# A change to a kernel

A Trainium2 kernel in Tile. Each change is traced through the code before it is run; then its result is given, and at the end why.

## The inputs

From the reference program:

~~~python
D_MODEL = 1024
BATCH = 1
SEQ = 1024
DEPTH = 1
MLA_HEADS = 8
MLA_Q_LORA = 384
MLA_KV_LORA = 256
MLA_NOPE = 64
MLA_ROPE = 32
MLA_V = 64
MLA_W = MLA_HEADS * MLA_V
ROPE_THETA = 10000.0
Q_BLOCK = 128
MLSTM_HEADS = 4
MLSTM_DH = 128
MLSTM_W = MLSTM_HEADS * MLSTM_DH
MLSTM_CHUNK = 64
CONV_WIDTH = 5
D_FF = 4 * D_MODEL
NORM_EPS = 1e-6
IN_SPLITS = (MLA_Q_LORA, MLA_KV_LORA, MLA_ROPE, MLSTM_W, MLSTM_W, MLSTM_W, MLSTM_W, 4 * MLSTM_HEADS, D_MODEL, D_MODEL)
IN_COLS = MLA_Q_LORA + MLA_KV_LORA + MLA_ROPE + 4 * MLSTM_W + 4 * MLSTM_HEADS + 2 * D_MODEL
kernel_name = "hybrid_mla_mlstm_gated_block"
_drawn_inputs = setup_inputs
def setup_inputs(seed: int = 0) -> dict:
    key = jax.random.key(seed)
    ks = jax.random.split(key, 24)
    def nrm(k, shape, fan_in):
        return jax.random.normal(k, shape, jnp.float32) * (fan_in ** -0.5)
    def gain(k, shape):
        return 1.0 + 0.02 * jax.random.normal(k, shape, jnp.float32)
    x = jax.random.normal(ks[0], (BATCH, SEQ, D_MODEL), jnp.float32)
    offset = jax.random.randint(ks[1], (BATCH, 1), 0, 1024, dtype=jnp.int32)
    positions = jnp.arange(SEQ, dtype=jnp.int32)[None, :] + offset
    fgate_base = jnp.linspace(3.0, 6.0, MLSTM_HEADS, dtype=jnp.float32)
    return {
        "x": x,
        "positions": positions,
        "norm_mix_g": gain(ks[2], (DEPTH, D_MODEL)),
        "w_in": nrm(ks[3], (DEPTH, D_MODEL, IN_COLS), D_MODEL),
        "mla_q_norm_g": gain(ks[4], (DEPTH, MLA_Q_LORA)),
        "mla_w_uq": nrm(ks[5], (DEPTH, MLA_Q_LORA, MLA_HEADS * (MLA_NOPE + MLA_ROPE)), MLA_Q_LORA),
        "mla_kv_norm_g": gain(ks[6], (DEPTH, MLA_KV_LORA)),
        "mla_w_ukv": nrm(ks[7], (DEPTH, MLA_KV_LORA, MLA_HEADS * (MLA_NOPE + MLA_V)), MLA_KV_LORA),
        "mlstm_conv_w": nrm(ks[8], (DEPTH, CONV_WIDTH, 1, 2 * MLSTM_W), CONV_WIDTH),
        "mlstm_conv_b": 0.02 * jax.random.normal(ks[9], (DEPTH, 2 * MLSTM_W), jnp.float32),
        "mlstm_igate_b": 0.1 * jax.random.normal(ks[10], (DEPTH, 2, MLSTM_HEADS), jnp.float32),
        "mlstm_fgate_b": fgate_base + 0.1 * jax.random.normal(ks[11], (DEPTH, 2, MLSTM_HEADS), jnp.float32),
        "mlstm_out_norm_g": gain(ks[12], (DEPTH, MLSTM_W)),
        "w_branch_mla": nrm(ks[13], (DEPTH, MLA_W, D_MODEL), MLA_W),
        "w_branch_mlstm": nrm(ks[14], (DEPTH, MLSTM_W, D_MODEL), MLSTM_W),
        "w_out": nrm(ks[15], (DEPTH, D_MODEL, D_MODEL), D_MODEL),
        "norm_mlp_g": gain(ks[16], (DEPTH, D_MODEL)),
        "w_mlp_up": nrm(ks[17], (DEPTH, D_MODEL, D_FF), D_MODEL),
        "w_mlp_down": nrm(ks[18], (DEPTH, D_FF, D_MODEL), D_FF),
        "norm_final_g": gain(ks[19], (D_MODEL,)),
    }
def setup_inputs(seed=0):
    import zlib
    import numpy as np
    out = dict(_drawn_inputs(seed))
    spreads = {}
    factors = {'norm_mix_g': 5.039,
     'mla_q_norm_g': 8.0,
     'mla_kv_norm_g': 8.0,
     'mlstm_conv_b': 64.0,
     'mlstm_igate_b': 64.0,
     'mlstm_out_norm_g': 37.321,
     'norm_mlp_g': 8.96,
     'norm_final_g': 8.171}
    for name, (base, spread) in spreads.items():
        noise = np.random.default_rng([zlib.crc32(name.encode()), seed]).standard_normal(out[name].shape)
        drawn = base * np.exp(spread * noise) if base else spread * noise
        out[name] = __import__('jax').numpy.asarray(drawn.astype(out[name].dtype))
    for name, factor in factors.items():
        out[name] = (out[name] * factor).astype(out[name].dtype)
    return out
~~~

## The kernel

This version passes the check below. Parts that the changes do not touch are left out, as marked.

~~~python
import math
from contextlib import ExitStack
import numpy as np
import concourse.bass as bass
import concourse.tile as tile
from concourse import mybir
from concourse.masks import make_identity
from concourse._compat import with_exitstack
F32 = mybir.dt.float32
F32R = mybir.dt.float32r
I32 = mybir.dt.int32
AF = mybir.ActivationFunctionType
ALU = mybir.AluOpType
AX = mybir.AxisListType
PSUM = bass.MemoryType.PSUM
P = 128
S = 1024
D = 1024
NT = S // P
KT = D // P
EPS = 1e-6
QL, KVL, ROPE, NOPE, VD = 384, 256, 32, 64, 64
MH = 8
LH, DH = 4, 128
DFF = 4096
IN_COLS = 4784
OFF_CQ, OFF_CKV, OFF_MQ, OFF_MK, OFF_MV, OFF_MO, OFF_MG, OFF_GA, OFF_GB = (
    0, 384, 672, 1184, 1696, 2208, 2720, 2736, 3760)
SCALE = (NOPE + ROPE) ** -0.5
CSC = 0.25 * DH ** -0.5
NEG = -1.0e30
VW = DH + 2
@with_exitstack
def kernel_body(ctx: ExitStack, tc: tile.TileContext, x, positions, norm_mix_g, w_in, mla_q_norm_g,
# ... lines 35 to 39 left out
    const = ctx.enter_context(tc.tile_pool(name="const", bufs=1))
    sm = ctx.enter_context(tc.tile_pool(name="small", bufs=4))
    sl = ctx.enter_context(tc.tile_pool(name="slots", bufs=NSLOT))
    wp = ctx.enter_context(tc.tile_pool(name="wp", bufs=NWR))
    dr = ctx.enter_context(tc.tile_pool(name="dr", bufs=16, space=bass.MemoryType.DRAM))
    psa = ctx.enter_context(tc.tile_pool(name="psa", bufs=2, space=PSUM))
    psb = ctx.enter_context(tc.tile_pool(name="psb", bufs=4, space=PSUM))
    ctx.enter_context(nc.allow_non_contiguous_dma(reason="weight column blocks"))
    cnt = [0]
    def nm(p):
        cnt[0] += 1
        return f"{p}{cnt[0]}"
    def slot(shape, dt=F32, p="s"):
        return sl.tile(shape, dt, tag="s", name=nm(p))
    def small(shape, dt=F32, tag="m", bufs=4):
        return sm.tile(shape, dt, tag=tag, name=nm("m"), bufs=bufs)
    def bankA(p="a"):
        return psa.tile([P, 1024], F32, tag="A", name=nm(p))
    def bankB(p="b"):
        return psb.tile([P, 512], F32, tag="B", name=nm(p))
    def dump(name, ap, dst):
        if name in dbg:
            nc.sync.dma_start(out=dst(dbg[name]), in_=ap)
    def split(h, l, src, scale=None, eng=None):
        if scale is None:
            nc.scalar.copy(out=h, in_=src)
            (eng or nc.vector).tensor_tensor(out=l, in0=src, in1=h.bitcast(F32), op=ALU.subtract)
        else:
            nc.scalar.activation(out=h, in_=src, func=AF.Copy, scale=scale)
            nc.vector.scalar_tensor_tensor(out=l, in0=src, scalar=scale, in1=h.bitcast(F32),
                                           op0=ALU.mult, op1=ALU.subtract)
    class Stream:
        def __init__(self, ahead=2, eng=None):
            self.eng = eng or nc.vector
            self.plan, self.where, self.done, self.pos, self.ahead = [], {}, {}, 0, ahead
            self.raw = []
        def add(self, key, w, cols, K):
            N = sum(n for _, n in cols)
            per = max(1, 1024 // N)
            for k0 in range(0, K // P, per):
                kn = min(per, K // P - k0)
                self.plan.append((key, [w[k0 * P:(k0 + kn) * P, c:c + n] for c, n in cols], kn, N))
            self.where[key] = len(self.plan)
        def load(self, upto):
            for i in range(self.pos + len(self.raw), min(len(self.plan), upto)):
                ky, segs, kn, N = self.plan[i]
                raw = wp.tile([P, kn, N], F32, tag="wr", name=nm("wr"))
                o = 0
                for ap in segs:
                    n = ap.shape[-1]
                    nc.sync.dma_start(out=raw[:, :, o:o + n], in_=ap.rearrange("(k p) n -> p k n", p=P))
                    o += n
                self.raw.append(raw)
        def fetch(self, upto):
            while self.pos < min(len(self.plan), upto):
                self.load(self.pos + 1)
                raw = self.raw.pop(0)
                ky, segs, kn, N = self.plan[self.pos]
                self.pos += 1
                h = slot([P, kn, N], F32R, "wh")
                l = slot([P, kn, N], F32R, "wl")
                split(h, l, raw, eng=self.eng)
                self.done.setdefault(ky, []).extend((h[:, k, :], l[:, k, :]) for k in range(kn))
        def get(self, key):
            self.fetch(self.where[key] + self.ahead)
            return self.done.pop(key)
    def urgent(g, off):
        while True:
            with tc.high_priority(offset=off):
                try:
                    c = next(g)
                except StopIteration:
                    return
            yield c
    def woven(*gs):
        gs = [[g, float(tot), 0.0] for g, tot in gs]
        while gs:
            e = min(gs, key=lambda e: e[2] / e[1])
            try:
                c = next(e[0])
                e[2] += c
                yield c
            except StopIteration:
                gs.remove(e)
    clock, later_on = [0.0], []
    def defer(delay, fn):
        later_on.append((clock[0] + delay, fn))
        later_on.sort(key=lambda e: e[0])
    def settle(upto=None):
        while later_on and (upto is None or later_on[0][0] <= upto):
            later_on.pop(0)[1]()
    def weave(*gs):
        for c in woven(*gs):
            clock[0] += c
            settle(clock[0])
    def seq(*gs):
        for g in gs:
            yield from g
    class Tr:
        def __init__(self, kt):
            self.kt = kt
            self.h = [[None] * ((kt + 1) // 2) for _ in range(2)]
            self.l = [[None] * ((kt + 1) // 2) for _ in range(2)]
        def alloc(self, half, j):
            if 2 * j + 1 < self.kt:
                self.h[half][j] = slot([P, 2, 512], F32R, "th")
                self.l[half][j] = slot([P, 2, 512], F32R, "tl")
            elif half == 0:
                h, l = slot([P, 2, 512], F32R, "th"), slot([P, 2, 512], F32R, "tl")
                for i in range(2):
                    self.h[i][j], self.l[i][j] = h[:, i:i + 1, :], l[:, i:i + 1, :]
        def whole(self, half, k):
            return self.h[half][k // 2][:, k % 2, :], self.l[half][k // 2][:, k % 2, :]
        def tile(self, t, k):
            c = slice((t % 4) * P, (t % 4 + 1) * P)
            h, l = self.whole(t // 4, k)
            return h[:, c], l[:, c]
    def nat_mm(ps, tr, t, wts, extra=()):
        n = len(wts)
        for k in range(n):
            xh, xl = tr.tile(t, k)
            wh, wl = wts[k]
            nc.tensor.matmul(out=ps, lhsT=xh, rhs=wh, start=(k == 0), stop=False)
            nc.tensor.matmul(out=ps, lhsT=xh, rhs=wl, start=False, stop=False)
            nc.tensor.matmul(out=ps, lhsT=xl, rhs=wh, start=False, stop=(k == n - 1))
    def tr_mm_halves(ps, tr, wts):
        n = tr.kt
        for half in range(2):
            o = ps[:, half * 512:(half + 1) * 512]
            for k in range(n):
                xh, xl = tr.whole(half, k)
                nc.tensor.matmul(out=o, lhsT=wts[k][0], rhs=xh, start=(k == 0), stop=False)
                nc.tensor.matmul(out=o, lhsT=wts[k][0], rhs=xl, start=False, stop=False)
                nc.tensor.matmul(out=o, lhsT=wts[k][1], rhs=xh, start=False, stop=(k == n - 1))
                yield 0.65
    def tr_mm(ps, tr, wts):
        n = tr.kt
        for k in range(n):
            for half in range(2):
                xh, xl = tr.whole(half, k)
                o = ps[:, half * 512:(half + 1) * 512]
                nc.tensor.matmul(out=o, lhsT=wts[k][0], rhs=xh, start=(k == 0), stop=False)
                nc.tensor.matmul(out=o, lhsT=wts[k][0], rhs=xl, start=False, stop=False)
            for half in range(2):
                xh, _ = tr.whole(half, k)
                o = ps[:, half * 512:(half + 1) * 512]
                nc.tensor.matmul(out=o, lhsT=wts[k][1], rhs=xh, start=False, stop=(k == n - 1))
            yield 1.3
    wi = w_in[0]
    HD = NOPE + ROPE
    GROUPS = ((0, 1, 2), (3, 4, 5), (6, 7))
    FC = 2
    w_ml, w_ga, w_la, w_at, w_mg, w_ff = Stream(2), Stream(1), Stream(3), Stream(0), Stream(), Stream()
    for h in range(LH):
        cols = [(OFF_MV + h * DH, DH), (OFF_MO + h * DH, DH)]
        if h == 0:
            w_ml.add(("vo", h), wi, cols + [(OFF_MG, 16)], D)
        for i, off in enumerate((OFF_MQ, OFF_MK)):
            w_ml.add(("qk", h, i), wi, [(off + h * DH, DH)], D)
        if h > 0:
            w_ml.add(("vo", h), wi, cols, D)
    for m in range(8):
        w_ga.add(("ga", m), wi, [(OFF_GA + m * P, P)], D)
    for m in range(8):
        w_ga.add(("gb", m), wi, [(OFF_GB + m * P, P)], D)
        w_ga.add(("wb", m), w_branch_mlstm[0], [(m * P, P)], LH * DH)
    w_la.add("cq", wi, [(OFF_CQ, QL)], D)
    w_la.add("ckv", wi, [(OFF_CKV, KVL + ROPE)], D)
    for hs in GROUPS:
        w_at.add(("uq", hs[0]), mla_w_uq[0], [(hs[0] * HD, len(hs) * HD)], QL)
        w_at.add(("ukv", hs[0]), mla_w_ukv[0], [(hs[0] * P, len(hs) * P)], KVL)
    for m in range(8):
        w_mg.add(("wa", m), w_branch_mla[0], [(m * P, P)], MH * VD)
    for n in range(2):
        w_mg.add(("wo", n), w_out[0], [(n * 512, 512)], D)
    NF = DFF // P
    order = [("up", 0)]
    for f0 in range(0, NF, FC):
        order += [("up", f) for f in range(f0 + 1, min(f0 + FC + 1, NF))] + [("dn", f) for f in range(f0, f0 + FC)]
    for kind, f in order:
        if kind == "up":
            w_ff.add((kind, f), w_mlp_up[0], [(f * P, P)], D)
        else:
            w_ff.add((kind, f), w_mlp_down[0][f * P:(f + 1) * P], [(0, D)], P)
    xt = [slot([P, 1024], F32, "x") for _ in range(8)]
    def load_x(*ts):
        for t in ts:
            nc.sync.dma_start(out=xt[t], in_=x[0, t * P:(t + 1) * P, :])
    boot = slot([P, 1024], F32, "boot")
    nc.scalar.dma_start(out=boot[0:8, 0:P], in_=norm_mix_g[0].rearrange("(k p) -> k p", p=P))
    load_x(0, 1)
    nc.scalar.dma_start(out=boot[0:8, P:2 * P].bitcast(I32), in_=positions[0].rearrange("(c p) -> c p", p=P))
    w_ml.load(1)
    load_x(2, 3)
    w_ml.load(3)
    load_x(4, 5, 6, 7)
    stage = boot[0:80, 0:P]
    pos_i, pos_f = boot[0:8, P:2 * P].bitcast(I32), boot[0:8, 2 * P:3 * P]
    tri = [boot[:, (3 + d) * P:(4 + d) * P] for d in range(2)]
    gates = boot[:, 5 * P:6 * P].rearrange("p (i d c h) -> p i d c h", i=2, d=2, c=8)
    rr = boot[:, 6 * P:6 * P + 64]
    ident = boot[:, 7 * P:8 * P]
    make_identity(nc, ident)
    identr = const.tile([P, P], F32R, name="identr")
    nc.vector.tensor_copy(out=identr, in_=ident)
    ident = identr.bitcast(F32)
    ones_c = const.tile([P, 1], F32, name="ones_c")
    nc.vector.memset(ones_c, 1.0)
    negm = []
    for d in range(2):
        t = tri[d]
        nc.gpsimd.memset(t, 1.0)
        sgn = 1 if d == 0 else -1
        nc.gpsimd.affine_select(out=t, in_=t, pattern=[[sgn, P]], compare_op=ALU.is_ge, fill=0.0, base=0,
                                channel_multiplier=-sgn)
        r = const.tile([P, P], F32R, name=f"neg{d}")
        nc.vector.tensor_scalar(out=r, in0=t, scalar1=-NEG, scalar2=NEG, op0=ALU.mult, op1=ALU.add)
        negm.append(r)
    mhalf = const.tile([P, 4], F32, name="mhalf")
    nc.gpsimd.memset(mhalf, -0.5)
    def rstd(mean, n):
        t = small([P, 4], tag="rs0")
        nc.gpsimd.tensor_scalar(out=t[:, :n], in0=mean, scalar1=EPS, scalar2=1.0, op0=ALU.add, op1=ALU.mult)
        r = small([P, 4], tag="rs1")
        nc.gpsimd.tensor_tensor(out=r[:, :n], in0=t[:, :n], in1=mhalf[:, :n], op=ALU.pow)
        return r
    vec_rows = [("gmix", norm_mix_g, 8), ("gq", mla_q_norm_g, 3), ("gkv", mla_kv_norm_g, 2),
                ("cb", mlstm_conv_b, 8), ("go", mlstm_out_norm_g, 4), ("gmlp", norm_mlp_g, 8)]
    vo, r0 = {}, 0
    for n, ap, k in vec_rows:
        vo[n] = r0
        r0 += k
    vo["cw"] = r0
    r0 += 40
    bias_bc = const.tile([P, 2, 2, 4], F32, name="bias_bc")
    pv = bankB()
    nc.tensor.transpose(out=pv[:, 0:8], in_=stage[0:8], identity=ident[0:8, 0:8])
    vmix = const.tile([P, 8], F32, name="vmix")
    nc.vector.tensor_copy(out=vmix, in_=pv[:, 0:8])
    vecs = const.tile([P, 80], F32, name="vecs")
    def load_vecs():
        for n, ap, k in vec_rows[1:]:
            nc.sync.dma_start(out=stage[vo[n]:vo[n] + k, :], in_=ap[0].rearrange("(k p) -> k p", p=P))
        nc.sync.dma_start(out=stage[vo["cw"]:r0, :], in_=mlstm_conv_w[0, :, 0, :].rearrange("j (m p) -> (j m) p", p=P))
        nc.sync.dma_start(out=bias_bc[:, 0], in_=mlstm_igate_b.broadcast_to([P, 2, 4]))
        nc.sync.dma_start(out=bias_bc[:, 1], in_=mlstm_fgate_b.broadcast_to([P, 2, 4]))
    def late_vecs():
        pv = bankB()
        nc.tensor.transpose(out=pv[:, 0:r0], in_=stage[0:r0], identity=ident[0:r0, 0:r0])
        nc.vector.tensor_copy(out=vecs[:, 0:r0], in_=pv[:, 0:r0])
        nc.vector.tensor_scalar(out=vecs[:, vo["go"]:vo["go"] + 4], in0=vecs[:, vo["go"]:vo["go"] + 4], scalar1=0.5,
                                scalar2=None, op0=ALU.mult)
    def vec(n, i):
        return vecs[:, vo[n] + i:vo[n] + i + 1]
    xT = Tr(8)
    def norm_x(t):
        ms = small([P, 4], tag="ms")
        jk = slot([P, 1024], F32, "j")
        nc.scalar.activation(out=jk, in_=xt[t], func=AF.Square, scale=1.0 / 32.0, accum_out=ms[:, 0:1])
        r = rstd(ms[:, 0:1], 1)
        if t == 0:
            nc.vector.tensor_scalar(out=xt[t], in0=xt[t], scalar1=r[:, 0:1], scalar2=None, op0=ALU.mult)
        else:
            nc.gpsimd.tensor_scalar(out=xt[t], in0=xt[t], scalar1=r[:, 0:1], scalar2=1.0, op0=ALU.mult, op1=ALU.mult)
    def transpose_x(q):
        half, c = q // 2, slice((q % 2) * 256, (q % 2) * 256 + 256)
        for k2 in range(4):
            if q % 2 == 0:
                xT.alloc(half, k2)
            pb = bankB()
            for i in range(2):
                for j in range(2):
                    nc.tensor.transpose(out=pb[:, (i * 2 + j) * P:(i * 2 + j + 1) * P],
                                        in_=xt[q * 2 + j][:, (k2 * 2 + i) * P:(k2 * 2 + i + 1) * P], identity=ident)
            for i in range(2):
                h, l = xT.whole(half, k2 * 2 + i)
                split(h[:, c], l[:, c], pb[:, i * 256:(i + 1) * 256], vmix[:, k2 * 2 + i:k2 * 2 + i + 1])
    norm_x(0)
    norm_x(1)
    load_vecs()
    w_ml.fetch(1)
    norm_x(2)
    norm_x(3)
    transpose_x(0)
    w_ml.fetch(3)
    transpose_x(1)
    for t in range(4, 8):
        norm_x(t)
    w_ml.fetch(w_ml.where["vo", 0] + 1)
    posT = const.tile([P, 8], F32, name="posT")
    def positions_in():
        nc.gpsimd.tensor_copy(out=pos_f, in_=pos_i)
        pp = bankB()
        nc.tensor.transpose(out=pp[:, 0:8], in_=pos_f, identity=ident[0:8, 0:8])
        nc.vector.tensor_copy(out=posT, in_=pp[:, 0:8])
    rot = {}
    def rotary():
# ... lines 337 to 345 left out
        for w in range(2):
            nc.vector.tensor_tensor(out=ang[:, w], in0=posT.unsqueeze(2).broadcast_to([P, 8, 16]),
                                    in1=invt.unsqueeze(1).broadcast_to([P, 8, 16]), op=ALU.mult)
            nc.vector.tensor_scalar(out=cyc[:, w], in0=ang[:, w], scalar1=float(np.float32(1 / (2 * math.pi))),
                                    scalar2=0.25 if w == 0 else 0.0, op0=ALU.mult, op1=ALU.add)
        nc.vector.tensor_scalar(out=cyc, in0=cyc, scalar1=12582912.0, scalar2=None, op0=ALU.add)
        nc.vector.tensor_scalar(out=cyc, in0=cyc, scalar1=12582912.0, scalar2=None, op0=ALU.subtract)
        c1 = 6.28125
        c2 = float(np.float32(math.ldexp(round(math.ldexp(2 * math.pi - c1, 20)), -20)))
        c3 = float(np.float32(2 * math.pi - c1 - c2))
        for cc in (c1, c2, c3):
            nc.vector.scalar_tensor_tensor(out=ang, in0=cyc, scalar=-cc, in1=ang, op0=ALU.mult, op1=ALU.add)
        nc.vector.tensor_scalar(out=ang[:, 0], in0=ang[:, 0], scalar1=math.pi / 2, scalar2=None, op0=ALU.add)
        nc.vector.tensor_scalar(out=ang, in0=ang, scalar1=-3.1415925, scalar2=3.1415925, op0=ALU.max, op1=ALU.min)
        nc.scalar.activation(out=cs, in_=ang, func=AF.Sin)
        dump("cs", cs, lambda o: o)
        cos2, sin2 = [tab[:, w * 256:(w + 1) * 256].rearrange("p (t a i) -> p t a i", t=8, a=2) for w in range(2)]
        nc.vector.tensor_copy(out=cos2, in_=cs[:, 0].unsqueeze(2).broadcast_to([P, 8, 2, 16]))
        nc.vector.tensor_scalar(out=sin2[:, :, 0, :], in0=cs[:, 1], scalar1=-1.0, scalar2=None, op0=ALU.mult)
        nc.vector.tensor_copy(out=sin2[:, :, 1, :], in_=cs[:, 1])
        rot.update(cos=cos2, sin=sin2, k=tab[:, 512:768].rearrange("p (t d) -> p t d", t=8))
    G = {}
    def gt(n, shape=(P, 64), dt=F32):
        return const.tile(list(shape), dt, name="g_" + n)
    def gs(gtmp):
        i = [0]
        def take(shape=(P, 64), dt=F32):
            n = int(np.prod(shape[1:]))
            ap = gtmp[0:shape[0], i[0]:i[0] + n]
            i[0] += n
            if len(shape) == 3:
                ap = ap.rearrange("p (a b) -> p a b", a=shape[1])
            return ap
        return take
    def v4(ap):
        return ap.rearrange("p (d c h) -> p d c h", d=2, c=8)
# ... lines 382 to 429 left out
        gmx, bl, cmn = gb[:, 0], gb[:, 1], gb[:, 2]
# ... lines 431 to 471 left out
    def mlstm_in(h):
        v, th, qk = {}, {}, []
        def vo():
            wt = w_ml.get(("vo", h))
            N = 2 * DH + (16 if h == 0 else 0)
# ... lines 477 to 501 left out
        def conv():
            for i in range(2):
# ... lines 504 to 512 left out
                for j in (0, 1, 3, 4):
                    o = j - 2
                    a, b = max(0, -o), min(S, S - o)
                    nc.vector.scalar_tensor_tensor(out=acc[:, a:b], in0=raw[:, a + o:b + o],
                                                   scalar=vec("cw", j * 8 + m), in1=acc[:, a:b], op0=ALU.mult,
                                                   op1=ALU.add)
                def silu(raw=raw, acc=acc):
                    nc.scalar.activation(out=raw, in_=acc, func=AF.Tanh, scale=0.5)
                    nc.vector.scalar_tensor_tensor(out=acc, in0=raw, scalar=1.0, in1=acc, op0=ALU.add, op1=ALU.mult)
                    defer(DCONV[1], parts)
                def parts(acc=acc):
                    hh = slot([P, 1024], F32R, "qh")
                    ll = slot([P, 1024], F32R, "ql")
                    split(hh, ll, acc)
                    qk.append((acc, hh, ll))
# ... lines 528 to 531 left out
    def mlstm_core(h):
        settle()
        v, th, ((_, qh, ql), (k2, kh, kl)) = inp.pop(h)
# ... lines 535 to 565 left out
        W = [None, None]
# ... lines 567 to 584 left out
        def st(c, d):
            return cst[c // 4][:, c % 4, d, :]
# ... lines 587 to 640 left out
        def squares(q, nd):
            ms = small([P, 4], tag="ms")
            for c in range(4):
                nc.scalar.activation(out=nd[:, c, 0, 0:DH], in_=y[:, q * 4 + c, :], func=AF.Square, scale=DH ** -0.5,
                                     accum_out=ms[:, c:c + 1])
            r = rstd(ms[:, 0:4], 4)
            defer(DY[2], lambda: gate(q, r))
        def gate(q, r):
            for c in range(4):
                cc = q * 4 + c
                nc.vector.scalar_tensor_tensor(out=y[:, cc, :], in0=y[:, cc, :], scalar=r[:, c:c + 1],
                                               in1=th[:, cc, :], op0=ALU.mult, op1=ALU.mult)
# ... lines 653 to 682 left out
    def flip_y():
        settle()
        for h in range(LH):
            for q in range(2):
                if h % 2 == 0:
                    yT_tr.alloc(q, h // 2)
                pb = bankB()
                for c in range(4):
                    nc.tensor.transpose(out=pb[:, c * P:(c + 1) * P], in_=ynat[h][:, q * 4 + c, :], identity=ident)
                a, b = yT_tr.whole(q, h)
                split(a, b, pb, vec("go", h))
                yield 0.45
    siga, brb = [], []
    def gate_a(ms):
        for m in ms:
            wt = w_ga.get(("ga", m))
            pa = bankA()
            yield from tr_mm(pa, xT, wt)
            s = slot([P, 1024], F32, "sg")
            nc.scalar.activation(out=s, in_=pa, func=AF.Tanh, scale=0.5)
            nc.vector.tensor_scalar(out=s, in0=s, scalar1=0.5, scalar2=0.5, op0=ALU.mult, op1=ALU.add)
            dt_ = dr.tile([P, 1024], F32, tag="siga", name=nm("da"), bufs=8)
            nc.sync.dma_start(out=dt_, in_=s)
            siga.append(dt_)
    def gate_b():
        for m in range(8):
# ... lines 709 to 720 left out
            dt_ = dr.tile([P, 1024], F32, tag="brb", name=nm("db"), bufs=8)
# ... lines 722 to 724 left out
    up = {}
    cq, ckv = Tr(3), Tr(2)
    def rope(dst, src, t, hn, eng):
        s4 = src.rearrange("p h (a i) -> p h a i", a=2)
        d4 = dst.rearrange("p h (a i) -> p h a i", a=2)
        tmp = small([P, 3, 2, 16], tag="rp", bufs=2)[:, 0:hn]
        sin, cos = (rot[n][:, t].unsqueeze(1).broadcast_to([P, hn, 2, 16]) for n in ("sin", "cos"))
        eng.tensor_tensor(out=tmp, in0=s4[:, :, ::-1, :], in1=sin, op=ALU.mult)
        eng.tensor_tensor(out=d4, in0=s4, in1=cos, op=ALU.mult)
        eng.tensor_tensor(out=d4, in0=d4, in1=tmp, op=ALU.add)
    def latents():
        def flip(tr, kn, g, half, cn):
            for k in range(kn):
                if k % 2 == 0:
                    tr.alloc(half, k // 2)
                pb = bankB()
                for j in range(4):
                    nc.tensor.transpose(out=pb[:, j * P:(j + 1) * P], in_=cn[j // 2][:, j % 2, k * P:(k + 1) * P],
                                        identity=ident)
                h_, l_ = tr.whole(half, k)
                split(h_, l_, pb, vec(g, k))
                yield 0.45
# ... lines 747 to 777 left out
    TIN, TCORE, TMM = 42.0, 14.5, 10.4
# ... lines 779 to 790 left out
    def up_flip(half, qs, QK):
        for i in range(len(QK)):
            for w in range(2):
                pb = bankB()
                for j in range(4):
                    nc.tensor.transpose(out=pb[0:HD, j * P:(j + 1) * P], in_=qs[j][:, w, i, :], identity=ident)
                tt = slot([P, 2, 512], F32R, "qkT")
                split(tt[0:HD, 0], tt[0:HD, 1], pb[0:HD, :], SCALE if w == 0 else None)
                QK[i][w].append(tt)
                yield 0.45
    def up_first(heads):
        hn, h0 = len(heads), heads[0]
        wq, wkv = w_at.get(("uq", h0)), w_at.get(("ukv", h0))
        per = 1024 // (hn * P)
        per = 4 if per >= 4 else 2
        VV = [slot([P, per, hn, 2, VD], F32R, "vv") for _ in range(8 // per)]
        QK = [[[], []] for _ in heads]
        for half in range(2):
            qs = []
            for j in range(4):
                t = half * 4 + j
                pa = bankA()
                nat_mm(pa[:, 0:hn * HD], cq, t, wq)
                nat_mm(pa[:, 512:512 + hn * P], ckv, t, wkv)
                pq = pa[:, 0:hn * HD].rearrange("p (h d) -> p h d", h=hn)
                pk = pa[:, 512:512 + hn * P].rearrange("p (h d) -> p h d", h=hn)
                qk_ = slot([P, 2, hn, HD], F32, "qk")
                nc.scalar.copy(out=qk_[:, 0], in_=pq)
                nc.scalar.copy(out=qk_[:, 1, :, 0:NOPE], in_=pk[:, :, 0:NOPE])
                rope(qk_[:, 0, :, NOPE:HD], qk_[:, 0, :, NOPE:HD], t, hn, nc.gpsimd)
                nc.gpsimd.tensor_copy(out=qk_[:, 1, :, NOPE:HD],
                                      in_=rot["k"][:, t:t + 1, :].broadcast_to([P, hn, ROPE]))
                vt = VV[t // per][:, t % per]
                split(vt[:, :, 0, :], vt[:, :, 1, :], pk[:, :, NOPE:P])
                qs.append(qk_)
                yield 2.1
                if h0 == 0 and t == 1:
                    yield from up.pop("last flip")
            if half == 0:
                if h0 == 0:
                    q0 = qs
                else:
                    yield from up_flip(0, qs, QK)
            elif h0 == 0:
                yield from up_flip(0, q0, QK)
        up[h0] = (VV, QK, qs)
    def up_second(heads):
        VV, QK, qs = up.pop(heads[0])
        for i, hd in enumerate(heads):
            qkv[hd] = (QK[i][0], QK[i][1], [v[:, j, i] for v in VV for j in range(v.shape[1])])
        yield from up_flip(1, qs, QK)
    probs = {}
    def scores(hd, q):
        Q, K, _ = qkv[hd]
        probs[hd, q] = []
        for j in range(2):
            t = (q * 2 + j) % 4
            qt = Q[q // 2][0:HD, :, t * P:(t + 1) * P]
            pa = bankA()
            for kk in range(2):
                o = pa[:, kk * 512:(kk + 1) * 512]
                kt_ = K[kk][0:HD]
                nc.tensor.matmul(out=o, lhsT=qt[:, 0], rhs=kt_[:, 0], start=True, stop=False)
                nc.tensor.matmul(out=o, lhsT=qt[:, 0], rhs=kt_[:, 1], start=False, stop=False)
                nc.tensor.matmul(out=o, lhsT=qt[:, 1], rhs=kt_[:, 0], start=False, stop=True)
            with tc.high_priority(offset=HP):
                st_ = small([P, 4], tag="st", bufs=12)
                nc.vector.tensor_reduce(out=st_[:, 0:1], in_=pa, axis=AX.X, op=ALU.max, negate=True)
                pn = slot([P, 1024], F32, "P")
                nc.scalar.activation(out=pn, in_=pa, func=AF.Exp, bias=st_[:, 0:1], accum_out=st_[:, 1:2])
            nc.vector.reciprocal(out=st_[:, 2:3], in_=st_[:, 1:2])
            nc.gpsimd.tensor_scalar(out=pn, in0=pn, scalar1=st_[:, 2:3], scalar2=1.0, op0=ALU.mult, op1=ALU.mult)
            probs[hd, q].append(pn)
            yield 1.3
    steps, pts, av = [], {}, {}
    def flip_p(step):
        hd, q, k2 = step
        Pn = probs[hd, q]
        pb = bankB()
        for k in range(2):
            for j in range(2):
                nc.tensor.transpose(out=pb[:, (k * 2 + j) * P:(k * 2 + j + 1) * P],
                                    in_=Pn[j][:, (k2 * 2 + k) * P:(k2 * 2 + k + 1) * P], identity=ident)
        pt = slot([P, 2, 512], F32R, "pt")
        split(pt[:, 0], pt[:, 1], pb)
        pts[step] = pt
    def apply_v(step):
        hd, q, k2 = step
        VV = qkv[hd][2]
        if k2 == 0:
            av[0] = bankB("av")
        po = av[0]
        pt = pts.pop(step)
        for k in range(2):
            kt = k2 * 2 + k
# ... lines 886 to 889 left out
        if k2 == 3:
            lo, hi = (slice(0, 64), slice(64, 128)) if hd % 2 == 0 else (slice(64, 128), slice(0, 64))
            yo = yA[hd // 2][lo, q * 256:(q + 1) * 256]
            nc.scalar.copy(out=yo, in_=po[hi, 0:256])
            nc.vector.tensor_tensor(out=yo, in0=po[lo, 0:256], in1=yo, op=ALU.add)
    LAG, FLAG = 2, 4
    pend = []
    def values():
        hd, q = pend.pop(0)
        for k2 in range(4):
            steps.append((hd, q, k2))
            flip_p(steps[-1])
            yield 0.44
            if len(steps) > FLAG:
                apply_v(steps.pop(0))
                yield 0.43
    def attend(hd):
        for q in range(4):
            if len(pend) < LAG:
                yield from scores(hd, q)
            else:
                yield from woven((scores(hd, q), 2.6), (values(), 3.5))
            pend.append((hd, q))
    for n, heads in enumerate(GROUPS):
        if n == 0:
            weave((up_first(heads), 1.0))
            rest = up_second(heads)
            next(rest)
            next(rest)
            weave((attend(0), 21.0), (rest, 8.0))
        for hd in heads[1 if n == 0 else 0:-1]:
            if hd == heads[-2] and n + 1 < len(GROUPS):
                w_at.fetch(2 * n + 4)
            weave((attend(hd), 1.0))
        if n + 1 < len(GROUPS):
            weave((attend(heads[-1]), 24.4), (up_first(GROUPS[n + 1]), 19.5))
            weave((values(), 3.5), (up_second(GROUPS[n + 1]), 2.7))
        else:
            w_mg.fetch(1)
            weave((attend(heads[-1]), 1.0))
    w_mg.fetch(2)
    while pend:
        weave((values(), 1.0))
    while steps:
        apply_v(steps.pop(0))
    for m in range(4):
        dump("y_attn", yA[m], lambda o, m=m: o[m])
    yAt = Tr(4)
    for half in range(2):
        for k in range(4):
            if k % 2 == 0:
                yAt.alloc(half, k // 2)
            a, b = yAt.whole(half, k)
            split(a, b, yA[k][:, half * 512:(half + 1) * 512])
    mg = Tr(8)
    for m in range(8):
        if m % 2 == 0:
            for half in range(2):
                mg.alloc(half, m // 2)
        wt = w_mg.get(("wa", m))
        sa = slot([P, 1024], F32, "sa")
        nc.sync.dma_start(out=sa, in_=siga[m])
        sb = slot([P, 1024], F32, "sb")
        nc.sync.dma_start(out=sb, in_=brb[m])
        pa = bankA()
        weave(((tr_mm_halves if m == 0 else tr_mm)(pa, yAt, wt), 1.0))
        nc.vector.tensor_tensor(out=sa, in0=pa, in1=sa, op=ALU.mult)
        nc.vector.tensor_tensor(out=sa, in0=sa, in1=sb, op=ALU.add)
        for half in range(2):
            a, b = mg.whole(half, m)
            split(a, b, sa[:, half * 512:(half + 1) * 512])
    wo = [w_mg.get(("wo", n)) for n in range(2)]
    w_ff.fetch(1)
    x2T = Tr(8)
    xm = []
    for half in range(2):
        xn = []
        ms = small([P, 4], tag="ms")
        for j in range(4):
            t = half * 4 + j
            xx = slot([P, 1024], F32, "xm")
            nc.sync.dma_start(out=xx, in_=x[0, t * P:(t + 1) * P, :])
            pa = bankA()
            for n in range(2):
                nat_mm(pa[:, n * 512:(n + 1) * 512], mg, t, wo[n])
            nc.vector.tensor_tensor(out=xx, in0=pa, in1=xx, op=ALU.add)
            dump("xmid", xx, lambda o, t=t: o[t])
            y = slot([P, 1024], F32, "xn")
            nc.scalar.activation(out=y, in_=xx, func=AF.Square, scale=1.0 / 32.0, accum_out=ms[:, j:j + 1])
            r = rstd(ms[:, j:j + 1], 1)
            nc.vector.tensor_scalar(out=y, in0=xx, scalar1=r[:, 0:1], scalar2=None, op0=ALU.mult)
            xm.append(xx)
            xn.append(y)
        for k in range(8):
            if k % 2 == 0:
                x2T.alloc(half, k // 2)
            pb = bankB()
            for j in range(4):
                nc.tensor.transpose(out=pb[:, j * P:(j + 1) * P], in_=xn[j][:, k * P:(k + 1) * P], identity=ident)
            h_, l_ = x2T.whole(half, k)
            split(h_, l_, pb, vec("gmlp", k))
    hidden = {}
    def up(f):
        pa = bankA()
        weave(((tr_mm_halves if f == 0 else tr_mm)(pa, x2T, w_ff.get(("up", f))), 1.0))
        r = slot([P, 1024], F32, "u")
        nc.scalar.activation(out=r, in_=pa, func=AF.Relu)
        nc.vector.tensor_tensor(out=r, in0=pa, in1=r, op=ALU.mult)
        a, b = slot([P, 1024], F32R, "hh"), slot([P, 1024], F32R, "hl")
        split(a, b, r)
        hidden[f] = (a, b)
    up(0)
    for f0 in range(0, NF, FC):
        for f in range(f0 + 1, min(f0 + FC + 1, NF)):
            up(f)
        hid = [hidden.pop(f) for f in range(f0, f0 + FC)]
        wd = [w_ff.get(("dn", f))[0] for f in range(f0, f0 + FC)]
        last = f0 + FC == NF
        if last:
            gf = slot([P, 1024], F32, "gf")
            nc.sync.dma_start(out=gf, in_=norm_final_g.unsqueeze(0).broadcast_to([P, 1024]))
        def down(t, i, pos):
            a, b = hid[i]
            wh, wl = wd[i]
            ts_ = slice(t * P, (t + 1) * P)
            for n in range(2):
                c = slice(n * 512, (n + 1) * 512)
                nc.tensor.matmul(out=pos[n], lhsT=a[:, ts_], rhs=wh[:, c], start=(i == 0), stop=False)
                nc.tensor.matmul(out=pos[n], lhsT=a[:, ts_], rhs=wl[:, c], start=False, stop=False)
            for n in range(2):
                c = slice(n * 512, (n + 1) * 512)
                nc.tensor.matmul(out=pos[n], lhsT=b[:, ts_], rhs=wh[:, c], start=False, stop=(i == FC - 1))
        def finish(t, pos):
            with tc.high_priority(offset=HPM):
                for n in range(2):
                    c = slice(n * 512, (n + 1) * 512)
                    nc.vector.tensor_tensor(out=xm[t][:, c], in0=pos[n], in1=xm[t][:, c], op=ALU.add)
            if last:
                ms = small([P, 4], tag="ms")
                y = slot([P, 1024], F32, "o")
                nc.scalar.activation(out=y, in_=xm[t], func=AF.Square, scale=1.0 / 32.0, accum_out=ms[:, 0:1])
                r = rstd(ms[:, 0:1], 1)
                nc.vector.scalar_tensor_tensor(out=y, in0=xm[t], scalar=r[:, 0:1], in1=gf, op0=ALU.mult, op1=ALU.mult)
                nc.sync.dma_start(out=out[0, t * P:(t + 1) * P, :], in_=y)
        for t2 in range(4):
            pair = [(t, [bankB(), bankB()]) for t in (2 * t2, 2 * t2 + 1)]
            if last and t2 == 0:
                for i in range(FC):
                    for t, pos in pair:
                        down(t, i, pos)
                for t, pos in pair:
                    finish(t, pos)
            else:
                for t, pos in pair:
                    for i in range(FC):
                        down(t, i, pos)
                    finish(t, pos)
NSLOT, NWR, HP, HPM, HPC, DCONV, DY = 47, 3, 30, 60, 0, (7.0, 3.0), (0.5, 2.0, 2.5)
_INS = ["x", "positions", "norm_mix_g", "w_in", "mla_q_norm_g", "mla_w_uq", "mla_kv_norm_g", "mla_w_ukv",
        "mlstm_conv_w", "mlstm_conv_b", "mlstm_igate_b", "mlstm_fgate_b", "mlstm_out_norm_g", "w_branch_mla",
        "w_branch_mlstm", "w_out", "norm_mlp_g", "w_mlp_up", "w_mlp_down", "norm_final_g"]
def kernel(**inputs):
    import concourse.bacc as _bacc
    from concourse.bass_utils import run_bass_kernel_spmd as _run
    nc = _bacc.Bacc("TRN2", target_bir_lowering=False, num_devices=1)
    arrays, args = {}, []
    for name in _INS:
        a = np.ascontiguousarray(inputs[name])
        arrays[f"in_{name}"] = a
        args.append(nc.dram_tensor(f"in_{name}", a.shape, mybir.dt.from_np(a.dtype), kind="ExternalInput").ap())
    args.append(nc.dram_tensor("out_0", (1, S, D), F32, kind="ExternalOutput").ap())
    with tile.TileContext(nc) as tc:
        kernel_body(tc, *args)
    r = _run(nc, [arrays], core_ids=[0])
    return r.results[0]["out_0"]
~~~

## The check

Each version is built for the chip and then run in the instruction-level simulator with its race detector on. The run must end, and the outputs must be finite and agree with the reference within bounds. A version can fail by a data race, a semaphore race, a deadlock, NaN or inf, wrong values, a read of memory that it has not written, or a refusal by the build. The simulator fills memory that was never written with NaN and refuses most reads of bytes that still belong to an earlier tile. Tile gives a tile its slot at its first write; tiles of one tag take their slots in the order in which the code first writes them, while other ready work may be reordered; a deadlock over slots is found when the kernel is built.

## Change 1, to the kernel above

~~~diff
--- before.py
+++ after.py
@@ -188,8 +188,7 @@
     wi = w_in[0]
     HD = NOPE + ROPE
     GROUPS = ((0, 1, 2), (3, 4, 5), (6, 7))
-    FC = 2
-    w_ml, w_ga, w_la, w_at, w_mg, w_ff = Stream(2), Stream(1), Stream(3), Stream(0), Stream(), Stream()
+    w_ml, w_ga, w_la, w_at, w_mg = Stream(2), Stream(1), Stream(3), Stream(0), Stream()
     for h in range(LH):
         cols = [(OFF_MV + h * DH, DH), (OFF_MO + h * DH, DH)]
         if h == 0:
@@ -213,14 +212,6 @@
     for n in range(2):
         w_mg.add(("wo", n), w_out[0], [(n * 512, 512)], D)
     NF = DFF // P
-    order = [("up", 0)]
-    for f0 in range(0, NF, FC):
-        order += [("up", f) for f in range(f0 + 1, min(f0 + FC + 1, NF))] + [("dn", f) for f in range(f0, f0 + FC)]
-    for kind, f in order:
-        if kind == "up":
-            w_ff.add((kind, f), w_mlp_up[0], [(f * P, P)], D)
-        else:
-            w_ff.add((kind, f), w_mlp_down[0][f * P:(f + 1) * P], [(0, D)], P)
     xt = [slot([P, 1024], F32, "x") for _ in range(8)]
     def load_x(*ts):
         for t in ts:
@@ -959,9 +950,104 @@
             a, b = mg.whole(half, m)
             split(a, b, sa[:, half * 512:(half + 1) * 512])
     wo = [w_mg.get(("wo", n)) for n in range(2)]
-    w_ff.fetch(1)
-    x2T = Tr(8)
-    xm = []
+    class Pair:
+        def __init__(self, p):
+            self.p, self.ops = p, {}
+        def load(self):
+            self.raw = []
+            for j in range(2):
+                raw = wp.tile([P, 8, P], F32, tag="wr", name=nm("wr"))
+                c = (2 * self.p + j) * P
+                nc.sync.dma_start(out=raw, in_=w_mlp_up[0][:, c:c + P].rearrange("(k p) n -> p k n", p=P))
+                self.raw.append(raw)
+        def plain(self):
+            a = self.raw[0]
+            h, l = slot([P, 8, P], F32R, "wh"), slot([P, 8, P], F32R, "wl")
+            split(h, l, a)
+            self.ops["11"], self.ops["12"] = (h[:, 0:4], l[:, 0:4]), (h[:, 4:8], l[:, 4:8])
+        def sums(self):
+            a, b = self.raw
+            u, v = slot([P, 2, 4, P], F32, "ws"), slot([P, 2, 4, P], F32, "ws")
+            nc.vector.tensor_tensor(out=u[:, 0], in0=b[:, 0:4], in1=b[:, 4:8], op=ALU.add)
+            nc.vector.tensor_tensor(out=u[:, 1], in0=u[:, 0], in1=a[:, 0:4], op=ALU.subtract)
+            h, l = slot([P, 2, 4, P], F32R, "wh"), slot([P, 2, 4, P], F32R, "wl")
+            split(h, l, u)
+            self.ops["S1"], self.ops["S2"] = [(h[:, i], l[:, i]) for i in range(2)]
+            nc.vector.tensor_tensor(out=v[:, 0], in0=a[:, 0:4], in1=b[:, 0:4], op=ALU.subtract)
+            nc.vector.tensor_tensor(out=v[:, 1], in0=a[:, 4:8], in1=u[:, 1], op=ALU.subtract)
+            h, l = slot([P, 2, 4, P], F32R, "wh"), slot([P, 2, 4, P], F32R, "wl")
+            split(h, l, v)
+            self.ops["S3"], self.ops["S4"] = [(h[:, i], l[:, i]) for i in range(2)]
+            w = slot([P, 2, 4, P], F32R, "w22")
+            split(w[:, 0], w[:, 1], b[:, 4:8])
+            self.ops["22"] = (w[:, 0], w[:, 1])
+    NP = DFF // P // 2
+    pairs = [Pair(p) for p in range(NP)]
+    EARLY = 3
+    B = {}
+    hidd = [dr.tile([P, 1024], F32, tag="hid", name=nm("hid"), bufs=DFF // P) for _ in range(DFF // P)]
+    xmd = [dr.tile([P, 1024], F32, tag="xmd", name=nm("xmd"), bufs=8) for _ in range(8)]
+    def product(o, a, b, first):
+        ah, al = pairs_op[a]
+        for k in range(4):
+            bh, bl = B[b][k // 2]
+            bh, bl = bh[:, k % 2], bl[:, k % 2]
+            for i, (x_, y_) in enumerate(((ah, bh), (ah, bl), (al, bh))):
+                nc.tensor.matmul(out=o, lhsT=x_[:, k], rhs=y_, start=(first and k == 0 and i == 0),
+                                 stop=(k == 3 and i == 2), skip_group_check=True)
+    early = {}
+    def up_first(p):
+        nonlocal pairs_op
+        pairs_op = pairs[p].ops
+        b1 = bankB()
+        product(b1, "11", "11", True)
+        t = slot([P, 2, 512], F32, "mu")
+        nc.scalar.copy(out=t[:, 0], in_=b1)
+        product(b1, "12", "21", False)
+        r = slot([P, 2, 512], F32, "r")
+        nc.scalar.copy(out=r[:, 0], in_=b1)
+        early[p] = (t, r)
+    def activate(p, j, r):
+        nc.scalar.activation(out=r, in_=r, func=AF.Relu)
+        nc.scalar.activation(out=r, in_=r, func=AF.Square)
+        nc.sync.dma_start(out=hidd[2 * p + j], in_=r.rearrange("p a n -> p (a n)"))
+    def up_pair(p):
+        nonlocal pairs_op
+        if p not in early:
+            pairs_op = pairs[p].ops
+            b1 = bankB()
+            t = slot([P, 2, 512], F32, "mu")
+            r0 = slot([P, 2, 512], F32, "r")
+            product(b1, "11", "11", True)
+            nc.scalar.copy(out=t[:, 0], in_=b1)
+        else:
+            t, r0 = early.pop(p)
+            b1 = None
+        pairs_op = pairs[p].ops
+        add = lambda o, x_, y_: nc.vector.tensor_tensor(out=o, in0=x_, in1=y_, op=ALU.add)
+        u3 = slot([P, 512], F32, "u3")
+        r1 = slot([P, 2, 512], F32, "r")
+        b2 = bankB()
+        product(b2, "S2", "T2", True)
+        add(t[:, 1], b2, t[:, 0])
+        if b1 is not None:
+            product(b1, "12", "21", False)
+            nc.scalar.copy(out=r0[:, 0], in_=b1)
+        product(b2, "S3", "T3", False)
+        add(u3, b2, t[:, 0])
+        b3 = bankB()
+        product(b3, "S1", "T1", True)
+        add(r1[:, 1], b3, u3)
+        product(b2, "22", "T4", False)
+        add(r1[:, 0], b2, t[:, 0])
+        activate(p, 1, r1)
+        product(b3, "S4", "22", False)
+        add(r0[:, 1], b3, t[:, 1])
+        activate(p, 0, r0)
+    pairs_op = None
+    pairs[0].load()
+    pairs[0].plain()
+    blk = {}
     for half in range(2):
         xn = []
         ms = small([P, 4], tag="ms")
@@ -974,36 +1060,77 @@
                 nat_mm(pa[:, n * 512:(n + 1) * 512], mg, t, wo[n])
             nc.vector.tensor_tensor(out=xx, in0=pa, in1=xx, op=ALU.add)
             dump("xmid", xx, lambda o, t=t: o[t])
+            nc.sync.dma_start(out=xmd[t], in_=xx)
             y = slot([P, 1024], F32, "xn")
             nc.scalar.activation(out=y, in_=xx, func=AF.Square, scale=1.0 / 32.0, accum_out=ms[:, j:j + 1])
             r = rstd(ms[:, j:j + 1], 1)
             nc.vector.tensor_scalar(out=y, in0=xx, scalar1=r[:, 0:1], scalar2=None, op0=ALU.mult)
-            xm.append(xx)
             xn.append(y)
-        for k in range(8):
-            if k % 2 == 0:
-                x2T.alloc(half, k // 2)
-            pb = bankB()
-            for j in range(4):
-                nc.tensor.transpose(out=pb[:, j * P:(j + 1) * P], in_=xn[j][:, k * P:(k + 1) * P], identity=ident)
-            h_, l_ = x2T.whole(half, k)
-            split(h_, l_, pb, vec("gmlp", k))
-    hidden = {}
-    def up(f):
-        pa = bankA()
-        weave(((tr_mm_halves if f == 0 else tr_mm)(pa, x2T, w_ff.get(("up", f))), 1.0))
-        r = slot([P, 1024], F32, "u")
-        nc.scalar.activation(out=r, in_=pa, func=AF.Relu)
-        nc.vector.tensor_tensor(out=r, in0=pa, in1=r, op=ALU.mult)
+        for q in range(4):
+            f = slot([P, 2, 512], F32, "xf")
+            for i in range(2):
+                k = 2 * q + i
+                pb = bankB()
+                for j in range(4):
+                    nc.tensor.transpose(out=pb[:, j * P:(j + 1) * P], in_=xn[j][:, k * P:(k + 1) * P], identity=ident)
+                nc.scalar.activation(out=f[:, i], in_=pb, func=AF.Copy, scale=vec("gmlp", k))
+            blk[q // 2, half, q % 2] = f
+            if half == 0 or q // 2 == 1:
+                h, l = slot([P, 2, 512], F32R, "bh"), slot([P, 2, 512], F32R, "bl")
+                split(h, l, f)
+                B.setdefault(f"{q // 2 + 1}{half + 1}", []).append((h, l))
+        if half == 0:
+            for p in range(EARLY):
+                if p > 0:
+                    pairs[p].load()
+                    pairs[p].plain()
+                up_first(p)
+    def block(name, q, o, a, b):
+        nc.vector.tensor_tensor(out=o, in0=a, in1=b, op=ALU.subtract)
+        h, l = slot([P, 2, 512], F32R, "bh"), slot([P, 2, 512], F32R, "bl")
+        split(h, l, o)
+        B.setdefault(name, []).append((h, l))
+    pairs[0].sums()
+    t1, t2 = {}, {}
+    for q in range(2):
+        t1[q], t2[q] = slot([P, 2, 512], F32, "xt"), slot([P, 2, 512], F32, "xt")
+        nc.vector.tensor_tensor(out=t1[q], in0=blk[0, 1, q], in1=blk[0, 0, q], op=ALU.subtract)
+        block("T2", q, t2[q], blk[1, 1, q], t1[q])
+    for q in range(2):
+        block("T3", q, blk[0, 1, q], blk[1, 1, q], blk[0, 1, q])
+    for q in range(2):
+        h, l = slot([P, 2, 512], F32R, "bh"), slot([P, 2, 512], F32R, "bl")
+        split(h, l, t1[q])
+        B.setdefault("T1", []).append((h, l))
+    for q in range(2):
+        block("T4", q, blk[1, 0, q], blk[1, 0, q], t2[q])
+    for p in range(NP):
+        if p + 1 < NP:
+            if p + 1 >= EARLY:
+                pairs[p + 1].load()
+                pairs[p + 1].plain()
+            pairs[p + 1].sums()
+        up_pair(p)
+        pairs[p] = None
+    FC = 4
+    xm = []
+    for t in range(8):
+        xx = slot([P, 1024], F32, "xm")
+        nc.sync.dma_start(out=xx, in_=xmd[t])
+        xm.append(xx)
+    def down_in(f):
+        u = wp.tile([P, 1024], F32, tag="wr", name=nm("u"))
+        nc.sync.dma_start(out=u, in_=hidd[f])
         a, b = slot([P, 1024], F32R, "hh"), slot([P, 1024], F32R, "hl")
-        split(a, b, r)
-        hidden[f] = (a, b)
-    up(0)
+        split(a, b, u)
+        raw = wp.tile([P, 1024], F32, tag="wr", name=nm("wr"))
+        nc.sync.dma_start(out=raw, in_=w_mlp_down[0][f * P:(f + 1) * P, :])
+        h, l = slot([P, 1024], F32R, "wh"), slot([P, 1024], F32R, "wl")
+        split(h, l, raw)
+        return (a, b), (h, l)
+    nxt = [down_in(f) for f in range(FC)]
     for f0 in range(0, NF, FC):
-        for f in range(f0 + 1, min(f0 + FC + 1, NF)):
-            up(f)
-        hid = [hidden.pop(f) for f in range(f0, f0 + FC)]
-        wd = [w_ff.get(("dn", f))[0] for f in range(f0, f0 + FC)]
+        hid, wd = [n[0] for n in nxt], [n[1] for n in nxt]
         last = f0 + FC == NF
         if last:
             gf = slot([P, 1024], F32, "gf")
@@ -1031,9 +1158,10 @@
                 r = rstd(ms[:, 0:1], 1)
                 nc.vector.scalar_tensor_tensor(out=y, in0=xm[t], scalar=r[:, 0:1], in1=gf, op0=ALU.mult, op1=ALU.mult)
                 nc.sync.dma_start(out=out[0, t * P:(t + 1) * P, :], in_=y)
+        nxt = []
         for t2 in range(4):
             pair = [(t, [bankB(), bankB()]) for t in (2 * t2, 2 * t2 + 1)]
-            if last and t2 == 0:
+            if f0 == 0 and t2 == 0:
                 for i in range(FC):
                     for t, pos in pair:
                         down(t, i, pos)
@@ -1044,6 +1172,8 @@
                     for i in range(FC):
                         down(t, i, pos)
                     finish(t, pos)
+            if not last:
+                nxt.append(down_in(f0 + FC + t2))
 NSLOT, NWR, HP, HPM, HPC, DCONV, DY = 47, 3, 30, 60, 0, (7.0, 3.0), (0.5, 2.0, 2.5)
 _INS = ["x", "positions", "norm_mix_g", "w_in", "mla_q_norm_g", "mla_w_uq", "mla_kv_norm_g", "mla_w_ukv",
         "mlstm_conv_w", "mlstm_conv_b", "mlstm_igate_b", "mlstm_fgate_b", "mlstm_out_norm_g", "w_branch_mla",
~~~

### Trace

1. Hunks in order.
 - Setup: `FC = 2`, `w_ff` and its `order` plan go.
 - Before the norm: class `Pair` is added. Its `load` fills two `wr` tiles of [P, 8, P] (pool `wp`, `bufs=NWR`); its `plain` and `sums` write tag `s` slots.
 - DRAM tiles `hid` (32 bufs) and `xmd` (8 bufs) are added, with `product`, `up_first`, `activate` and `up_pair`, which use B banks and slots.
 - Pair 0 is loaded and made plain before the half loop.
 - Half loop: `xx` is stored to `xmd`. Four `xf` blocks per half replace `x2T`. After half 0, three pairs are started early.
 - After the loop: `pairs[0].sums()`, the T blocks, and 16 turns of `up_pair`.
 - Down part: `FC = 4`, `xm` is reloaded, and `down_in` takes `u` and `raw` from `wr`.

2. Do any users of the removed stream remain? `w_ff.fetch(1)`, `w_ff.get(("up", f))` and `w_ff.get(("dn", f))` are all removed. The name `up_first` is defined again, but its old calls run earlier in Python order, and `up.pop` on the dictionary is also earlier. No name is missing.

3. Is the algebra right? With a as column tile 2p and b as tile 2p+1, A11 = `a[:, 0:4]`, A12 = `a[:, 4:8]`, A21 = `b[:, 0:4]`, A22 = `b[:, 4:8]`. `sums` gives S1 = A21+A22, S2 = S1−A11, S3 = A11−A21, S4 = A12−S2. The key `f"{q // 2 + 1}{half + 1}"` yields B11 and B21 at half 0 and B22 at half 1. T1 = B12−B11, T2 = B22−T1, T3 = B22−B12, and "T4" = B21−T2.
 C11 = P(11,11)+P(12,21). `t[:, 1]` = P1+P(S2,T2). `u3` adds P(S3,T3). `r1[:, 1]` = u3+P(S1,T1) = C22. `r1[:, 0]` = u3+A22(B21−T2) = C21. `r0[:, 1]` = t1+P(S1,T1)+P(S4,B22) = C12. All four match the block product.
 T3 overwrites `blk[0, 1, q]` only after t1 has read it in program order, and T4 likewise overwrites `blk[1, 0, q]` after its last other use. The values hold.

4. PSUM groups: `start=(first and k == 0 and i == 0)`, so the second product in a bank adds after a read of the partial sum. The Trainium skill's PSUM page says a synchronised read in the middle of a group is allowed, and that a matmul without `first_mm` adds where the bit is set. No second group opens in the same [P, 512] bank, since each is its own B tile of 2 KiB. This closes.

5. Operands: `activation(... Relu)` then `Square` in place gives relu(x)², as before. DVE adds such as `add(t[:, 1], b2, t[:, 0])` have one PSUM input, which is legal. GpSimd gets no PSUM operand. `rearrange("p a n -> p (a n)")` gives [P, 1024] for `hidd`. The later `down_in` read has a writer for every f from 0 to 31, through 2p+j.

6. Do the tag `s` slots last in half 0? `mg` holds 16 and `wo` holds 16 (two keys, 4 chunks each, h and l). Half 0 of `mg` is free after its last `nat_mm`, leaving 8. Pair 0 plain holds 2 and `xn` 4, so 30 once half 0 of `mg` is released. Four blocks of f, h, l add 12, giving at most 42, below 47. After `xn` goes, 38 remain.
 Three early pairs keep `t` and `r`, 6 slots. Their `wh` and `wl` are read only by the "11" and "12" products, so they go. That gives 36+6 = 42. Half 1 adds 4 `xn` and one `xx`: 47. It is tight but possible as far as the printed holders show.

7. Does the `wr` ring of three last through the early pairs? `NWR` is 3 in the final constants line, which the diff leaves alone. First writes in code order:
 - `pairs[0].load()`: p0a in slot 1, p0b in slot 2.
 - p = 1 after half 0, `pairs[p].load()`: p1a in slot 3, p1b needs a fourth.
 - p = 2: p2a, p2b need a fifth and sixth.
 Who releases p0a? `plain` reads it through `split(h, l, a)`, but `sums` begins `a, b = self.raw` and reads `a[:, 0:4]` and `a[:, 4:8]` again. p0b is read only in `sums`. p1a is also read by `pairs[1].sums()`, in the p = 0 turn of the final loop. So none of the three resident tiles has its last reader before `pairs[0].sums()`, which is written after the whole half loop.

8. Can `pairs[0].sums()` be moved up to break that wait, since other ready work may be reordered? Its inputs p0a and p0b are ready. But its first instruction writes `u`, a tag `s` tile made by `slot([P, 2, 4, P], F32, "ws")`. Tiles of one tag are first written in code order, so `u` must come after every earlier first write in tag `s`. One of those is pair 2's `h, l = slot([P, 8, P], F32R, "wh"), ...` in `plain`, and so are `xx` and `xn` of half 1.

9. The circle is followed. Pair 2's `wh` is first written by `nc.scalar.copy(out=h, in_=src)` with src = p2a. p2a's DMA needs a `wr` slot, after p1b in that tag. p1b needs p0a, p0b or p1a released. The earliest release is by `pairs[0].sums()`, whose `u` waits in tag `s` behind pair 2's `wh`. Each link needs the next and the last needs the first. Free slots in tag `s` do not help, as the hold is on order rather than count.
 Pair 1 itself proceeds as far as `plain` and `up_first(1)`, which use only p1a; the stop is at p1b and p2a.

10. Could the ring be larger or emptier than counted? Earlier `wr` tiles belong to the streams, whose raws are split and released; a leftover one would only worsen the count. `wp` is opened with `bufs=NWR` and the `wp.tile` calls give no own `bufs`. The supply is three against four needed for p1b, and five for p2a.

11. The steady loop, for comparison: at turn p the next pair loads two raws and `sums` follows at once, so with 3 slots it would run. `down_in` splits each `wr` tile straight after its load and also closes. Only the early part holds several pairs' raws at once.

12. Weighing: the algebra, PSUM groups, operand rules and DRAM round trips close, and the slot total reaches at most 47 from printed holders. The `wr` circle depends on no timing and holds on every schedule that keeps the order within a tag. The forecast is a deadlock over slots, found when the kernel is built.

Verdict before the run: it deadlocks (chance of passing: 4 in 100).

### Result

The version deadlocked.

~~~text
DeadlockException: Deadlock detected!
Tile wr1544_9455 (needed by I-9456, InstDMACopy from kernel.py::961) is waiting for a slot of tag 'wr' of pool 'wp' (bufs=3); all of that tag's slots are held by wr1495_9107, wr1496_9109, wr1543_9453.
Tile a1569_9650 (needed by I-9651, InstMatmult from kernel.py::162) is waiting for a slot of tag 'A' of pool 'psa' (bufs=2); all of that tag's slots are held by a1559_9530, a1564_9590.
If the tiles on a line above must be live at the same time, raise bufs= for their tag or give some of them another tag.
  line 1191, in kernel: with tile.TileContext(nc) as tc:
~~~

## Trying a fix

Steps 7 and 9 found it: `wr1495` and `wr1496` are pair 0's raws, `wr1543` is pair 1's first, and `wr1544` its second, against bufs=3. The early phase needs only each first raw, so the repair loads that alone and reloads both raws just before `sums`.

~~~diff
--- before.py
+++ after.py
@@ -954,7 +954,7 @@
         def __init__(self, p):
             self.p, self.ops = p, {}
-        def load(self):
+        def load(self, count=2):
             self.raw = []
-            for j in range(2):
+            for j in range(count):
                 raw = wp.tile([P, 8, P], F32, tag="wr", name=nm("wr"))
                 c = (2 * self.p + j) * P
@@ -1046,5 +1046,5 @@
         activate(p, 0, r0)
     pairs_op = None
-    pairs[0].load()
+    pairs[0].load(1)
     pairs[0].plain()
     blk = {}
@@ -1083,5 +1083,5 @@
             for p in range(EARLY):
                 if p > 0:
-                    pairs[p].load()
+                    pairs[p].load(1)
                     pairs[p].plain()
                 up_first(p)
@@ -1091,4 +1091,5 @@
         split(h, l, o)
         B.setdefault(name, []).append((h, l))
+    pairs[0].load()
     pairs[0].sums()
     t1, t2 = {}, {}
@@ -1107,6 +1108,6 @@
     for p in range(NP):
         if p + 1 < NP:
+            pairs[p + 1].load()
             if p + 1 >= EARLY:
-                pairs[p + 1].load()
                 pairs[p + 1].plain()
             pairs[p + 1].sums()
~~~

Each early `wr` tile is last read in `plain`, and later each pair holds two of three until its `sums`. Recounted in code order, tag `s` peaks at 46 of 47, both in half 1 and in `up_pair` with the next pair's operands ready, so its slots suffice. SBUF totals do not change; the reloads only read inputs. What remains is what the deadlock hid: the mid-group PSUM reads, and the added rounding of the block sums against the bounds. Chance of passing: 85 in 100.

The patched version passed the check.

The pass confirms that three `wr` buffers and 47 slots suffice, and that the sums stay within the bounds in the simulator; the patched version was not run on a chip. The patch cures the fault and keeps three early pairs, but gives up their early second raws and loads three first raws twice. The forecast's "both in half 1 and in `up_pair`" is wrong: `up_pair` peaks at 45, since S1's tiles can go before `r1`.

## Why change 1 failed

The rule is the one given with the check: tiles of one tag are first written in code order. Here the resident `wr` tiles are released only by readers in `sums`, which must write `u` after pair 2's `wh`, and that `wh` needs a `wr` tile that comes behind the waiting one, so none of them can be released. Before the change, `fetch` popped each raw and its `split` was the only reader; in the printed calls at most three raws were loaded ahead of it (`w_ml.load(3)`), so a short ring was enough.

On a chip. The build stops while the instructions are being ordered, so no program exists and nothing reaches a chip.

The trace in hindsight. The forecast was right. Steps 7 to 9 decided it: three resident tiles, the late reader `sums`, and the order within tag `s`. One number in step 6 is false, and the forecast does not rest on it.

Recounted: step 6's 30, 38 and second 42 hold, its first 42 holds only as an upper bound, and step 10's three against four and five hold. Step 6's last total, 47, is one too high. The fourth `xn` of half 1 is first written after the last `nat_mm`, when the rest of `mg` and `wo` can go. So at most three `xn` and one `xx` stand on the 42, which makes 46.

Step 8 rests on the stated order of first writes, not on a guess, and the result agrees. The trace did not foresee the line about tag `A`, though step 8 lists `xx` of half 1 among the tiles written before `u`, and it also stands behind pair 2's `wh`; that wait is likely a consequence, since `xx` empties those banks.

The pass of the patched version, which keeps `up_pair`, `product` and the T blocks, bears out steps 3 to 5 in the simulator. With 47 slots it does not tell 46 from 47; that rests on the recount.

To carry over. When a change runs several items ahead of a loop, count for each item every tile of its ring up to its last reader. Then check whether that reader must first write a tile of another tag that stands behind the items still waiting.
